# A change to a kernel

A Trainium2 kernel in raw Bass. Each change is traced through the code before it is run; then its result is given, and at the end why.

## The inputs

From the reference program:

~~~python
D_MODEL = 1024
BATCH = 1
SEQ = 256
DEPTH = 1
HEAD_DIM = 64
QBLOCK = 128
EPS = 1e-5
SWA_HEADS = 8
SWA_KV_HEADS = 2
SWA_WINDOW = 128
DIFF_HEADS = 4
NSA_HEADS = 8
NSA_KV_HEADS = 2
CMP_BLOCK = 32
CMP_STRIDE = 16
CMP_HIDDEN = 256
SEL_BLOCK = 64
SEL_TOPN = 16
SEL_QCHUNK = 32
NSA_WINDOW = 512
BRANCH_WIDTH = 512
N_BRANCHES = 3
N_EXPERTS = 32
TOP_K = 4
D_EXPERT = D_MODEL
SWIGLU_LIMIT = 7.0
SWIGLU_ALPHA = 1.702
MOE_BLOCK = 128
A_Q = SWA_HEADS * HEAD_DIM
A_KV = SWA_KV_HEADS * HEAD_DIM
B_QK = DIFF_HEADS * 2 * HEAD_DIM
B_V = DIFF_HEADS * 2 * HEAD_DIM
C_Q = NSA_HEADS * HEAD_DIM
C_KV = NSA_KV_HEADS * HEAD_DIM
NSA_GATES = NSA_HEADS * 3
MERGE_GATES = N_BRANCHES * D_MODEL
IN_SPLITS = (A_Q, A_KV, A_KV, B_QK, B_QK, B_V, C_Q, C_KV, C_KV, C_KV, C_KV, C_KV, C_KV, NSA_GATES, MERGE_GATES)
IN_WIDTH = sum(IN_SPLITS)
DEPTH_2 = 2
GRID_W = 64
CTX_LEN = 256
N_MOD = 9
D_FF = 2816
NA_HEADS = 8
NA_HEAD_DIM = 64
NA_WIDTH = NA_HEADS * NA_HEAD_DIM
NA_KH = 8
NA_KW = 16
def setup_inputs(seed=0):
    out = dict(first_inputs(seed))
    for name, value in second_inputs(seed + 1).items():
        if name != "x":
            out[name + "_2"] = value
    return out
def setup_inputs(seed=0):
    import zlib
    import numpy as np
    out = dict(_drawn_inputs(seed))
    spreads = {}
    factors = {'b_in': 3.574,
     'sinks': 7.095,
     'diff_lambda': 5.343,
     'cmp_pos': 5.94,
     'cmp_b1': 8.0,
     'cmp_b2': 8.0,
     'router_b': 3.652,
     'exp_b1': 8.0,
     'exp_b2': 8.0,
     'mod_b_2': 3.183,
     'norm_g_2': 3.962,
     'na_rpb_2': 8.0,
     'final_g_2': 2.865}
    for name, (base, spread) in spreads.items():
        noise = np.random.default_rng([zlib.crc32(name.encode()), seed]).standard_normal(out[name].shape)
        drawn = base * np.exp(spread * noise) if base else spread * noise
        out[name] = jnp.asarray(drawn.astype(out[name].dtype))
    for name, factor in factors.items():
        out[name] = (out[name] * factor).astype(out[name].dtype)
    return out
~~~

## The kernel

This version passes the check below. Parts that the changes do not touch are left out, as marked.

~~~python
from contextlib import ExitStack
import numpy as np
import concourse.bass as bass
from concourse import mybir
ALU = mybir.AluOpType
ACT = mybir.ActivationFunctionType
F32 = mybir.dt.float32
F32R = mybir.dt.float32r
BF16 = mybir.dt.bfloat16
I32 = mybir.dt.int32
AX_X = mybir.AxisListType.X
P = 128
D = 1024
T = 256
DC = D // P
TB = T // P
EPS1, EPS2 = 1e-5, 1e-6
# ... lines 18 to 25 left out
N_MOD = 9
# ... lines 27 to 36 left out
RING2, HIGHS = 8, 4
FFN_PASSES = ((0, 8), (8, 8), (16, 6))
FFNS = [(0, 0), (0, 1), (1, 0), (2, 0), (3, 0)]
CAP = 64
ROUNDS = -(-T // CAP)
PAIRS = N_EXPERTS // 2
# ... lines 43 to 66 left out
MODS = [(1, 0, g, 1) for g in range(6)] + [(2, layer, g, 2 if (layer, g) < (0, 5) else 1)
# ... lines 68 to 79 left out
PLACE_USES = [MOE_PLACES.count(q) for q in range(4)]
OVER_UNITS = ("gate0", "up0", "gate0_turn", "up0_turn", "down0", "result", "resultb")
OVER_PLACES = (0, 1, 2, 3, 0, 2, 1)
OVER_SLOTS, OVER_SIGNALS = 12, 9
OVER_AT = [0, 1, 2, 3, 4, 5, 6, 7, 16, 17, 18, 19]
MOE_USES = [PAIRS * PLACE_USES[q] + OVER_PLACES.count(q) for q in range(4)]
# ... lines 86 to 94 left out
class Plan:
# ... lines 96 to 101 left out
        self.place, self.landing, self.before = [], [], []
        self.since_mods = 0
        self.holder, self.times, self.places = {}, {}, RING1
        self.split_at, self.split_no = [], {}
# ... lines 106 to 115 left out
    def unit(self, name, n=1):
        self.units[name] = self.n_units
        self.n_units += n
# ... lines 119 to 124 left out
        before = self.n_mod_slots
# ... lines 126 to 148 left out
    def mod_slots(self, n):
        for _ in range(n):
            block_, layer, g, _ = MODS[self.n_mod_slots // 4]
# ... lines 152 to 156 left out
def make_plan():
# ... lines 158 to 209 left out
    p.moe_unit, p.moe_slot, p.moe_signals = p.n_units, len(p.stream), p.n_slot_signals
# ... lines 211 to 219 left out
    p.after_moe = p.n_units
    p.n_units = p.moe_unit + 4 * max(MOE_USES)
    p.unit("norm2")
    for e, (f, _) in enumerate(FFNS):
        if e >= 2:
            p.unit(f"norm{(7, 8, 10)[e - 2]}")
            p.since_mods = -2
        for ab in range(2):
            for n, (c0, nc_) in enumerate(FFN_PASSES):
                p.gemm(f"ffn{e}_{'ab'[ab]}{n}", "ffn_w13", f, DC, ab * FF + c0 * P, nc_ * P, 2,
                       mods_every=2, mods_end=len(MODS), split=True)
        if e < 2:
            p.unit(f"norm{4 + e}")
        p.gemm(f"ffn{e}_out", "ffn_w2", f, FC, 0, D, 2, mods_every=2, mods_end=len(MODS), split=True)
        assert e < 3 or p.n_mod_slots == 4 * len(MODS)
        if e == 1:
            p.gemm("even_qk", "even_w_in", 0, DC, 0, D, 2, split=True)
            p.gemm("even_vu", "even_w_in", 0, DC, D, D, 2, split=True)
            p.unit("norm6")
            p.gemm("even_ctx", "even_w_in", 0, DC, 512, D, 2, split=True)
# ... lines 240 to 249 left out
            p.gemm("even_out", "even_w_out", 0, DC, 0, D, 2)
        if e == 3:
            p.unit("norm9")
            for n in range(3):
                p.gemm(f"conv{n}", "conv_w_in", 0, DC, n * D, D, 2, split=True)
            p.gemm("conv_out", "conv_w_out", 0, DC, 0, D, 2)
# ... lines 256 to 269 left out
PLAN = make_plan()
U = PLAN.units
N_NORMS = 12
NORM_AFTER = {1: "w_out", 5: "ffn0_out", 7: "even_out", 8: "ffn2_out", 9: "ffn3_out", 10: "conv_out",
              11: "ffn4_out"}
ADDS = ["w_out", "ffn0_out", "ffn1_out", "even_out", "ffn2_out", "ffn3_out", "conv_out", "ffn4_out"]
NORM_SHIFT = {4: (0, 0, 1), 5: (0, 1, 0), 6: (0, 1, 1), 7: (0, 2, 0), 8: (1, 0, 0), 9: (1, 1, 0), 10: (1, 2, 0),
# ... lines 277 to 282 stand in the diff
    return sum(4 if in_parts(m) else m != 3 for m in range(n))
class Steps:
    def __init__(self, eng, sem):
        self.eng, self.sem, self.n, self.per_turn, self.turn, self.first = eng, sem, 0, 0, None, 0
# ... lines 287 to 291 left out
    def link(self, ins):
        self.done(ins)
        self.settle()
# ... lines 295 to 299 left out
def build(nc, ins, out):
    with ExitStack() as ctx:
# ... lines 302 to 304 left out
        def sem(name):
            if name not in sems:
                sems[name] = ctx.enter_context(nc.semaphore(name))
            return sems[name]
# ... lines 309 to 314 left out
        xT = sb("xT", [P, DC, T])
        hT_at = -(-nc.sbuf_base // 32) * 32
        hT = sb("hT", [P, DC, T])
        rstd = sb("rstd", [P, 2, T])
# ... lines 319 to 321 left out
        mod2 = sb("mod2", [P, 2, N_MOD, DC, 2])
        mod_sums = sb("mod_sums", [P, MOD_SUMS, D])
        stats = sb("stats", [P, 4, len(ATT), 4])
        small = sb("small", [P, 704])
# ... lines 326 to 330 left out
        def vec(name, *dims):
            at, width = VEC_AT[name]
            v = vecs[:, at:at + width]
            return v
# ... lines 335 to 337 left out
        ident, ones, before = const("ident"), const("ones"), const("before")
# ... lines 339 to 361 left out
        cT = area(0, DC, T)
# ... lines 363 to 390 left out
        h_nat_high, h_nat_low = rounded("h_nat_high", [P, TB, D]), rounded("h_nat_low", [P, TB, D])
        xg = rounded("xg", [P, DC, 2, 2 * CAP])
        hid = [rounded(f"hid{e}", [P, DC, 2, CAP]) for e in range(2)]
        sel = rounded("sel", [P, TB, 2, CAP])
# ... lines 395 to 399 left out
        w_high = sb_at("w_high", [P, HIGHS, SLOT], F32R, ring_at + 4 * RING2 * SLOT)
# ... lines 401 to 406 left out
        psum_full = sem("psum_full")
        psum_free = [sem(f"psum_free{i}") for i in range(4)]
        dve_steps = sem("dve_steps")
        def unit(u):
            return psum[:, u % 4, :]
        def open_unit(pe, u, turn=None, per_turn=0, free=None):
            n = u // 4
            if turn is not None:
                pe.wait_ge((free or psum_free)[u % 4], turn * (per_turn // 4) + n)
            elif n:
                pe.wait_ge((free or psum_free)[u % 4], n)
        def await_unit(eng, u, turn=None, per_turn=0, full=None):
            eng.wait_ge(full or psum_full, u + 1 if turn is None else turn * per_turn + (u + 1))
        def await_freed(eng, u, turn=None, per_turn=0, free=None):
            n = u // 4 + 1
            eng.wait_ge((free or psum_free)[u % 4], n if turn is None else turn * (per_turn // 4) + n)
        def await_slot(pe, s):
            pe.wait_ge(landed[PLAN.place[s]], 16 * PLAN.landing[s])
        def await_release(eng, s):
            kind, n = PLAN.released[s]
            eng.wait_ge({"slots": slots_used, "units": psum_full, "mods": sem("mod_slots_used")}[kind], n)
        def slot_ap(s, rows=2, cols=D):
            return ring[:, PLAN.place[s], 0:rows * cols].rearrange("p (k n) -> p k n", k=rows)
        def high_ap(m, cols):
# ... lines 431 to 439 stand in the diff
            return v.rearrange("p b (k n) -> p b k n", k=per_bank)
# ... lines 441 to 448 left out
        class Turn:
            def __init__(self, turn, experts, columns, full_base, free_base, signals, gathers, x):
# ... lines 451 to 453 left out
                self.full, self.used, self.free = (psum_full, slots_used, psum_free) if not x else \
# ... lines 455 to 462 left out
            def unit(self, name):
                return psum[:, self.place(name), :]
            def await_unit(self, eng, name):
                eng.wait_ge(self.full, self.full_base + (self.number(name) + 1))
            def await_freed(self, eng, name):
                eng.wait_ge(self.free[self.place(name)], self.free_base[self.place(name)] + (self.use(name) + 1))
            def open_unit(self, eng, name):
                eng.wait_ge(self.free[self.place(name)], self.free_base[self.place(name)] + self.use(name))
            def free_unit(self, ins_, name):
                ins_.then_inc(self.free[self.place(name)], 1)
# ... lines 473 to 487 left out
        def first_turn(i, experts=None):
            return Turn(i, experts or (i * 2, i * 2 + 1), i * 2, i * TURN_UNITS + PLAN.moe_unit,
                        [i * PLACE_USES[q] + PLAN.moe_unit // 4 for q in range(4)], PLAN.moe_signals, i, "")
# ... lines 491 to 516 left out
        def many(eng):
            eng.wait_ge(sem("count_ready"), 1)
            return eng.value_load(route_ints[0:1, 0:1], min_val=0, max_val=T)
# ... lines 520 to 523 left out
        def _(sp):
# ... lines 525 to 530 left out
            sp.dma_start(xT[:, :, :], ins["xT"].rearrange("(k p) t -> p k t", p=P)).then_inc(sem("x_landed"), 16)
# ... lines 532 to 539 left out
            with sp.If(many(sp) > CAP):
                sp.wait_ge(psum_full, PLAN.after_moe)
# ... lines 542 to 544 left out
            for part in range(H_PARTS):
                two = slice(2 * part, 2 * part + 2)
                sp.wait_ge(sem("y_parts"), part + 1)
                sp.dma_start(out.rearrange("(k p) t -> p k t", p=P)[:, two, :], hT[:, two, :]).then_inc(
# ... lines 549 to 551 left out
        def _(pool):
# ... lines 553 to 556 left out
            pool.wait_ge(sem("x_ready"), 7)
# ... lines 558 to 560 left out
        def _(act):
# ... lines 562 to 564 left out
            act.activation(cs[:, :], vec("c"), ACT.Silu).then_inc(sem("cond_ready"), 1)
            act.activation(cs2[:, :, :], vec("cond2").rearrange("p (k s) -> p k s", s=2), ACT.Silu).then_inc(
                sem("cond_ready"), 1)
            def norm(n, src, squares):
                if n in NORM_AFTER:
                    name = NORM_AFTER[n]
                    for part in range(4):
                        two = slice(2 * part, 2 * part + 2)
                        if part % 2 == 0:
                            act.wait_ge(sem("x_chunks"), 2 * ADDS.index(name) + part // 2 + 1)
                        else:
                            await_freed(act, U[name] + part // 2)
                        act.activation(squares[:, two, :], src[:, two, :], ACT.Square).then_inc(
                            sem("squares_ready"), 1)
                else:
                    act.activation(squares, src, ACT.Square).then_inc(sem("squares_ready"), 1)
                await_freed(act, U[f"norm{n}"])
                act.activation(rstd[:, 1, :], rstd[:, 0, :], ACT.Sqrt).then_inc(sem("root_ready"), 1)
# ... lines 583 to 589 left out
            for b in range(TB):
# ... lines 591 to 593 left out
                act.activation(small[:, 24 * b:24 * b + 24], unit(u)[:, 7 * P:7 * P + 24],
                               ACT.Sigmoid).then_inc(psum_free[u % 4], 1)
            def piece(name, z, dst):
# ... lines 597 to 601 left out
                last.then_inc(psum_free[u % 4], 1)
# ... lines 603 to 614 left out
            last.then_inc(psum_free[U["cmp_hidden"] % 4], 1)
# ... lines 616 to 625 left out
            def exps(s):
# ... lines 627 to 634 left out
                last.then_inc(psum_free[u % 4], 1)
                if kind == "swa":
                    act.activation(stats[:, 3, s, :], stats[:, 3, s, :], ACT.Exp).then_inc(sem("sink_exp"), 1)
            def turned(s):
# ... lines 639 to 642 left out
                act.activation(probsT[:, 0:n], unit(u)[:, 0:n], ACT.Copy).then_inc(psum_free[u % 4], 1)
# ... lines 644 to 656 left out
            act.activation(small[:, 400:408], small[:, 400:408], ACT.Sqrt).then_inc(sem("subln_root"), 1)
            for b in range(3):
                u = U["branch_turn"] + b
                await_unit(act, u)
                act.activation(oT[:, 4 * b:4 * b + 4, :], unit(u).rearrange("p (c t) -> p c t", c=4),
                               ACT.Copy).then_inc(psum_free[u % 4], 1)
            norm(1, xT[:, :, :], hT[:, :, :])
            act.wait_ge(sem("x_ready"), 1)
            act.dma_start(cT, ins["ctxT"].rearrange("(k p) t -> p k t", p=P)).then_inc(sem("ctx_landed"), 16)
# ... lines 666 to 683 left out
            act.activation(gateT[0:N_EXPERTS, :], unit(u)[0:N_EXPERTS, 0:T], ACT.Copy).then_inc(psum_free[u % 4], 1)
# ... lines 685 to 692 left out
            def high(c, *slots):
                for j in slots:
                    c.await_used(act, j - HIGHS)
                    c.await_slot(act, j)
                    act.activation(high_ap(j, D), slot_ap(PLAN.moe_slot + j), ACT.Copy).then_inc(
                        sem("expert_high_ready" + c.x), 1)
            def experts(c, last=False, over=False):
# ... lines 700 to 741 left out
                    gathered(half, c.unit(f"gather{half}"), c.x)
                if not last:
# ... lines 744 to 753 stand in the diff
                        act.wait_ge(full_x, r * ROUND_UNITS + (TURN_UNITS + half + 1))
                        gathered(half, psum[:, 2 + half, :], "_x")
# ... lines 756 to 758 left out
            for part in range(4):
                two = slice(2 * part, 2 * part + 2)
# ... lines 761 to 769 stand in the diff
                    m = highs[0]
                    s = PLAN.split_at[m]
                    cols = PLAN.stream[s][5]
                    if m < HIGHS:
                        await_release(act, moe_end - HIGHS + m)
                    else:
                        await_release(act, PLAN.split_at[m - HIGHS])
# ... lines 777 to 782 stand in the diff
                    if k % 2 == 0:
                        act.wait_ge(sem("h_whole"), H_PARTS * (n - 3) + k // 2 + 1)
                    last = act.activation(h_high[:, k, :], hT[:, k, :], ACT.Identity,
                                          bias=mod2[:, layer, 3 * which, k, t:t + 1])
                    if k % 2 == 1:
                        last.then_inc(sem("h_high_ready"), 1)
# ... lines 789 to 795 stand in the diff
                        await_unit(act, u)
# ... lines 797 to 802 stand in the diff
                    for half in range(2):
                        k = min(4, nc_ - 4 * half)
                        c = c0 + 4 * half
                        await_freed(act, U[name] + half)
                        act.activation(m_high[:, c:c + k, :], hm[:, c:c + k, :], ACT.Copy).then_inc(
                            sem("m_high_ready"), 1)
# ... lines 809 to 815 stand in the diff
                half, blk = r % 2, r // 2
                act.dma_start(rpb[64 * half:64 * half + 64, 8 * blk:8 * blk + 8, :],
                              ins["rpb"][:, :, (7 - r) * GRID_W:(7 - r + ROWS) * GRID_W]).then_inc(
                    sem("rpb_landed"), 16)
            def norm_ctx():
                act.wait_ge(sem("ctx_landed"), 16)
                norm(4, cT, hT[:, :, :])
                split_h(4)
            def norm_tokens():
                norm(5, xT[:, :, :], hT[:, :, :])
                split_h(5)
# ... lines 827 to 838 stand in the diff
            act.dma_start(pool_band, ins["pool_band"]).then_inc(sem("band_landed"), 16)
            norm(6, cT, hT[:, :, :])
            split_h(6)
            projected("even_ctx", (z2k[:, :, T:2 * T], 1.0), (z2v[:, :, T:2 * T], 1.0))
            for n in range(2):
                u = U["na_vturn"] + n
                await_unit(act, u)
                act.activation(vnat2[:, 2 * n:2 * n + 2, :], unit(u).rearrange("p (b c) -> p b c", b=2),
                               ACT.Copy).then_inc(psum_free[u % 4], 1)
            u = U["pool_map"]
            await_unit(act, u)
            act.activation(pool_mapped, unit(u).rearrange("p (b c) -> p b c", b=2), ACT.Copy).then_inc(
                psum_free[u % 4], 1)
            def na_exps(s):
# ... lines 853 to 859 left out
                last.then_inc(psum_free[u % 4], 1)
            def na_turned(s):
                u = U[f"na_turn{s}"]
                await_unit(act, u)
                act.activation(na_probsT, unit(u), ACT.Copy).then_inc(psum_free[u % 4], 1)
# ... lines 865 to 871 left out
            act.activation(cat[:, 0:4, :], unit(u).rearrange("p (c t) -> p c t", c=4), ACT.Copy).then_inc(
                psum_free[u % 4], 1)
            for n, e in ((7, 2), (8, 3)):
                norm(n, xT[:, :, :], hT[:, :, :])
                split_h(n)
                ffn(e)
            norm(9, xT[:, :, :], hT[:, :, :])
# ... lines 879 to 881 left out
            high_parts(ahead_of("conv2"))
            norm(10, xT[:, :, :], hT[:, :, :])
            split_h(10)
            ffn(4)
            norm(11, xT[:, :, :], hT[:, :, :])
        @block.tensor
        def _(pe):
            def gemm(name, k_chunks, n_chunks, operands, parts_ready=None, halves_last=False):
# ... lines 890 to 894 left out
                def products(k, js):
                    w = slot_ap(slots[k // 2], 2, n_chunks * P)
                    for j in js:
                        mm = pe.matmul(unit(u0 + j // 4)[:, (j % 4) * T:(j % 4 + 1) * T],
                                       w[:, k % 2, (c0 + j) * P:(c0 + j + 1) * P], rhs(k),
                                       start=(k == 0 and j % 2 == 0), stop=(k == k_chunks - 1),
                                       skip_group_check=True)
                        if k == k_chunks - 1 and (j % 4 == 3 or j == n - 1):
                            mm.then_inc(psum_full, 1)
                    if k % 2 == 1 and k != k_chunks - 1 and js[-1] == n - 1:
                        mm.then_inc(slots_used, 1)
                def await_parts(k):
                    if k % 2 == 0:
                        if parts_ready:
                            parts_ready(k)
                        await_slot(pe, slots[k // 2])
                together = k_chunks - 4 if halves_last else k_chunks
                for k in range(together):
                    await_parts(k)
                    products(k, range(n))
                for half in range(2):
                    for k in range(together, k_chunks):
                        if half == 0:
                            await_parts(k)
                        products(k, range(4 * half, 4 * half + 4))
            def split_gemm(name, k_chunks, n_chunks, high, low, parts_ready=None, halves_last=False):
                slots, u0 = PLAN.slots[name], U[name]
                def products(k, half):
                    s = slots[k // 2]
                    wh, wl = high_ap(PLAN.split_no[s], n_chunks * P), low_ap(s, n_chunks * P)
                    for j in range(4 * half, min(4 * half + 4, n_chunks)):
                        dst = unit(u0 + half)[:, (j % 4) * T:(j % 4 + 1) * T]
                        cols = slice(j * P, (j + 1) * P)
                        first, last = k == 0 and j % 2 == 0, k == k_chunks - 1
                        pe.matmul(dst, wh[:, k % 2, cols], high[:, k, :], start=first, stop=False,
                                  skip_group_check=True)
                        pe.matmul(dst, wh[:, k % 2, cols], low[:, k, :], start=False, stop=False,
                                  skip_group_check=True)
                        mm = pe.matmul(dst, wl[:, k % 2, cols], high[:, k, :], start=False, stop=last,
                                       skip_group_check=True)
                    if last:
                        mm.then_inc(psum_full, 1)
                    if half == 1 and k % 2 == 1 and not last:
                        mm.then_inc(slots_used, 1)
                def await_parts(k):
                    if k % 2 == 0:
# ... lines 941 to 950 stand in the diff
                for half in range(2):
                    for k in range(together, k_chunks):
                        if half == 0:
                            await_parts(k)
                        products(k, half)
            def after_norm(n):
                return lambda k: pe.wait_ge(sem("h_parts"), H_PARTS * (n - 3) + k // 2 + 1)
            def mod_sum(n):
# ... lines 959 to 967 left out
                mm.then_inc(psum_full, 1)
            def mod_sums_of(name):
                for n in PLAN.mods_after[name]:
                    mod_sum(n)
            def norm(n, squares):
                u = U[f"norm{n}"]
                open_unit(pe, u)
                for k in range(DC):
                    if k % 2 == 0 and (k == 0 or in_parts(n)):
                        pe.wait_ge(sem("squares_ready"), squares_before(n) + k // 2 + 1)
                    mm = pe.matmul(unit(u)[:, 0:T], ones, squares[:, k, :], start=(k == 0), stop=(k == DC - 1))
                    if n == 2:
                        mm = pe.matmul(unit(u)[:, 512:512 + T], mod_sums[:, 0, k * P:(k + 1) * P], squares[:, k, :],
                                       start=(k == 0), stop=(k == DC - 1))
                mm.then_inc(psum_full, 1)
            def h_rhs(k):
                return hT[:, k, :]
            pe.wait_ge(sem("consts_landed"), 16)
            norm(0, hT)
# ... lines 987 to 997 left out
            for b in range(TB):
# ... lines 999 to 1002 left out
                mm.then_inc(psum_full, 1)
            def piece(name):
# ... lines 1005 to 1008 left out
                for k in range(DC):
                    for j in range(2):
                        mm = pe.matmul(unit(u)[:, j * T:(j + 1) * T], w[:, k, j * P:(j + 1) * P], hT[:, k, :],
                                       start=(k == 0 and j == 0), stop=(k == DC - 1), skip_group_check=True)
                mm.then_inc(psum_full, 1)
# ... lines 1014 to 1026 left out
            mm.then_inc(psum_full, 1)
            hidden = small[:, 64:192].rearrange("p (m f c) -> p m f c", m=2, f=2)
            w2 = vec("cmp_w2").rearrange("p (m f c) -> p m f c", m=2, f=2)
# ... lines 1030 to 1041 left out
            mm.then_inc(psum_full, 1)
# ... lines 1043 to 1054 left out
            mm.then_inc(psum_full, 1)
            piece("zpiece3")
            pe.wait_ge(sem("cmp_probs"), 1)
            for b in range(TB):
# ... lines 1059 to 1062 left out
                mm.then_inc(psum_full, 1)
            def scores(s):
# ... lines 1065 to 1073 left out
                mm.then_inc(psum_full, 1)
            def turn(s):
# ... lines 1076 to 1084 left out
                mm.then_inc(psum_full, 1)
            def apply(s):
# ... lines 1087 to 1097 left out
                mm.then_inc(psum_full, 1)
# ... lines 1099 to 1108 left out
            mm.then_inc(psum_full, 1)
# ... lines 1110 to 1122 left out
            for br in range(3):
# ... lines 1124 to 1129 left out
                mm.then_inc(psum_full, 1)
# ... lines 1131 to 1141 left out
            for k in range(DC):
                if k % 2 == 0:
                    pe.wait_ge(sem("h1_parts"), k // 2 + 1)
                for b in range(TB):
                    mm = pe.transpose(unit(U["h_turn"] + b)[:, k * P:(k + 1) * P], hT[:, k, b * P:(b + 1) * P], ident)
                    if k == DC - 1:
                        mm.then_inc(psum_full, 1)
# ... lines 1149 to 1154 left out
            mm.then_inc(psum_full, 1)
# ... lines 1156 to 1164 left out
            pe.matmul(unit(u)[:, 2 * E:3 * E], ones, mask[:, E:2 * E], start=False, stop=True).then_inc(psum_full, 1)
# ... lines 1166 to 1170 left out
            mm.then_inc(psum_full, 1)
            await_freed(pe, u)
            pe.wait_ge(sem("b2_landed"), 16)
            for k in range(DC):
# ... lines 1175 to 1179 left out
                if k % 4 == 3:
                    mm.then_inc(psum_full, 1)
            for name in PLAN.pads:
                open_unit(pe, U[name])
                pe.matmul(unit(U[name])[:, 0:E], before, mask[:, 0:E], start=True, stop=True).then_inc(psum_full, 1)
# ... lines 1185 to 1196 left out
            for half in range(2):
                open_unit(pe, U["gather"] + half)
                gather(unit(U["gather"] + half), half).then_inc(psum_full, 1)
            pe.wait_ge(sem("xg_ready"), 2)
            for half in range(2):
                pe.sem_inc(psum_free[2 + half], 1)
            def experts(c, last=False, over=False):
# ... lines 1204 to 1220 left out
                def turn_rows(name, of, rows, e=None):
# ... lines 1222 to 1224 left out
                    for k in range(DC):
                        mm = pe.matmul(u[:, k * CAP:(k + 1) * CAP], moe_buf(rows)[:, k * P:(k + 1) * P], const("fold"),
# ... lines 1227 to 1254 left out
                def gathers_taken():
                    pe.wait_ge(sem("xg_ready" + c.x), c.gathers * 2 + 4)
                    for half in range(2):
                        pe.sem_inc(c.free[MOE_PLACES[MU[f"gather{half}"]]], 1)
# ... lines 1259 to 1274 left out
                gather_next()
                down(1, range(DC), 20)
# ... lines 1277 to 1288 stand in the diff
                    pe.wait_ge(sem("sel_ready_x"), r * (PAIRS + 1) + 1)
                    for half in range(2):
# ... lines 1291 to 1293 left out
                    for half in range(2):
                        pe.sem_inc(free_x[2 + half], 1)
                rounds_loop(pe, before_pairs, experts)
                for q in range(4):
                    pe.wait_ge(free_x[q], 1 + ROUND_USES[q] * (ROUNDS - 1))
            pe.sem_inc(psum_full, U["norm2"] - PLAN.after_moe)
            for q in range(4):
                if MOE_USES[q] < max(MOE_USES):
                    pe.sem_inc(psum_free[q], max(MOE_USES) - MOE_USES[q])
            norm(2, hT)
            def ffn(e, normed, norm_between=None):
                for ab in range(2):
                    for n, (c0, nc_) in enumerate(FFN_PASSES):
                        split_gemm(f"ffn{e}_{'ab'[ab]}{n}", DC, nc_, h_high, h_low,
                                   after_norm(normed) if (ab, n) == (0, 0) else None)
                        mod_sums_of(f"ffn{e}_{'ab'[ab]}{n}")
                if norm_between is not None:
                    norm(norm_between, hT)
                split_gemm(f"ffn{e}_out", FC, DC, m_high, m_low,
                           lambda k: pe.wait_ge(sem("ffn_hidden"), 6 * e + k // 4 + 1), halves_last=True)
                mod_sums_of(f"ffn{e}_out")
            ffn(0, 3, 4)
            ffn(1, 4, 5)
            split_gemm("even_qk", DC, DC, h_high, h_low, after_norm(5))
            split_gemm("even_vu", DC, DC, h_high, h_low)
            norm(6, hT)
# ... lines 1320 to 1322 left out
            for n in range(2):
# ... lines 1324 to 1330 left out
                mm.then_inc(psum_full, 1)
            await_freed(pe, U["even_vu"] + 1)
            pw = vec("pool_w").rearrange("p (g n) -> p g n", g=4)
# ... lines 1334 to 1339 left out
            mm.then_inc(psum_full, 1)
# ... lines 1341 to 1348 left out
            mm.then_inc(psum_full, 1)
            def na_scores(s):
# ... lines 1351 to 1357 left out
                mm.then_inc(psum_full, 1)
# ... lines 1359 to 1362 left out
            for s in range(len(NA_STEPS)):
# ... lines 1364 to 1373 left out
                mm.then_inc(psum_full, 1)
# ... lines 1375 to 1382 left out
                mm.then_inc(psum_full, 1)
# ... lines 1384 to 1390 left out
            mm.then_inc(psum_full, 1)
# ... lines 1392 to 1406 left out
        def _(dve):
# ... lines 1408 to 1413 left out
            def free(ins_, u):
                ins_.then_inc(psum_free[u % 4], 1)
            def finish(ins_, u, done):
                free(ins_, u)
                await_freed(dve, u)
                dve.sem_inc(sem(done), 1)
            dve.wait_ge(sem("vecs_landed"), 16)
            dve.wait_ge(sem("cond_ready"), 2)
            def mod_slot(i):
                n, pair = divmod(i, 4)
                block_, layer, g, conds = MODS[n]
# ... lines 1425 to 1445 left out
                if pair == 3:
                    dve.sem_inc(sem("mod_partials"), 1)
            def modulation(n):
                block_, layer, g, conds = MODS[n]
# ... lines 1450 to 1471 left out
            def root(n, eps):
# ... lines 1473 to 1475 left out
                dve.wait_ge(sem("root_ready"), n + 1)
                link(dve.reciprocal(rstd[:, 0, :], rstd[:, 1, :]))
            def norm(n, src, dst, scale, shift, eps):
                root(n, eps)
                parts(n, src, dst, scale, shift)
# ... lines 1481 to 1547 left out
            dve.tensor_tensor(small[:, 192:196], unit(u)[:, 30:128:32], vec("cmp_b1"), ALU.add).then_inc(
# ... lines 1549 to 1651 left out
            dve.tensor_scalar(small[:, 400:408], small[:, 400:408], 1.0 / P, EPS1, ALU.mult, ALU.add).then_inc(
# ... lines 1653 to 1737 left out
            dve.sem_inc(sem("gates_ready"), 1)
# ... lines 1739 to 1785 left out
            def low(c, *slots):
                for j in slots:
                    dve.wait_ge(sem("expert_high_ready" + c.x), c.turn * TURN_SLOTS + (j + 1))
                    dve.tensor_tensor(low_ap(PLAN.moe_slot + j, D), slot_ap(PLAN.moe_slot + j),
                                      high_ap(j, D).bitcast(F32), ALU.subtract).then_inc(
# ... lines 1791 to 1796 left out
            def experts(c, steps, last=False, over=False):
# ... lines 1798 to 1826 left out
                def add_over():
                    acc_to_x(steps.link)
                    for k in range(DC):
# ... lines 1830 to 1832 left out
                        last = dve.scalar_tensor_tensor(xT[:, k, :], c.unit(name)[:, (k % 4) * T:(k % 4 + 1) * T],
                                                        mod1[:, 5, k:k + 1], xT[:, k, :], ALU.mult, ALU.add)
# ... lines 1835 to 1853 left out
                low(c, 22, 23)
                if not last:
# ... lines 1856 to 1861 stand in the diff
                steps.leave(PAIRS)
            for k in range(DC):
                gain = vec("final1")[:, k:k + 1]
                last = dve.tensor_scalar(mod_sums[:, 0, k * P:(k + 1) * P], ones, gain, gain, ALU.mult, ALU.mult)
# ... lines 1866 to 1872 stand in the diff
                for name in ("result", "resultb"):
                    over_turn().await_freed(dve, name)
                dve.memset(acc, 0.0).then_inc(sem("acc_cleared"), 1)
                dve.wait_ge(sem("acc_cleared"), 1)
                dve.scalar_tensor_tensor(place2[:, :, 0:E], busiest[:, None, :].broadcast_to([P, TB, E]), -float(CAP),
                                         place2[:, :, 0:E], ALU.mult, ALU.add).then_inc(sem("busiest_shifted"), 1)
                dve.wait_ge(sem("busiest_shifted"), 1)
                def before_pairs(r):
                    dve.tensor_scalar(place2[:, :, 0:E], place2[:, :, 0:E], -float(CAP), None, ALU.add).then_inc(
# ... lines 1882 to 1885 left out
                def later(c, last=False):
# ... lines 1887 to 1889 left out
                rounds_loop(dve, before_pairs, later)
                acc_to_x(lambda last: last.then_inc(sem("x_final"), 1))
                dve.wait_ge(sem("x_final"), 1)
# ... lines 1893 to 1911 stand in the diff
                    if s in PLAN.split_no:
                        m, cols = PLAN.split_no[s], PLAN.stream[s][5]
                        dve.wait_ge(sem("w_high_ready"), m + 1)
                        dve.tensor_tensor(low_ap(s, cols), slot_ap(s, 2, cols), high_ap(m, cols).bitcast(F32),
                                          ALU.subtract).then_inc(sem("w_split"), 1)
                    elif mods_done[0] < len(PLAN.mod_at) and PLAN.mod_at[mods_done[0]] == s:
# ... lines 1918 to 1923 stand in the diff
            def ffn(e, layer, which, between=None):
                t = FFNS[e][1]
                for n in range(len(FFN_PASSES)):
# ... lines 1927 to 1933 stand in the diff
                        dst = hm[:, c0 + 4 * half:c0 + 4 * half + k, :]
# ... lines 1935 to 1940 stand in the diff
                        dve.wait_ge(sem("m_high_ready"), 6 * e + 2 * n + half + 1)
                        dve.tensor_tensor(m_low[:, c:c + k, :], hm[:, c:c + k, :],
                                          m_high[:, c:c + k, :].bitcast(F32), ALU.subtract).then_inc(
                            sem("ffn_hidden"), 1)
                    modulations_of(f"ffn{e}_b{n}")
                if between:
                    between()
                low_parts(ahead_of(f"ffn{e}_out"))
                finish(*add_to((xT, cT)[t], U[f"ffn{e}_out"], mod2[:, layer, 3 * which + 2, :, t]), "x_ready")
                modulations_of(f"ffn{e}_out")
            parts(3, xT, hT, gain3, mod2[:, 0, 0, :, 0])
            dve.wait_ge(sem("root_ready"), 4)
            link(dve.reciprocal(small[:, 0:T], small[:, T:2 * T]))
            for k in range(DC):
                last = dve.scalar_tensor_tensor(xT[:, k, :], xT[:, k, :], vec("final1")[:, k:k + 1], small[:, 0:T],
                                                ALU.mult, ALU.mult)
            link(last)
            ffn(0, 0, 0, lambda: norm2(4, 0, 0, 1))
            ffn(1, 0, 0, lambda: norm2(5, 0, 1))
            low_parts(ahead_of("even_qk"))
            low_parts(ahead_of("even_vu"))
            norm2(6, 0, 1, 1)
            low_parts(ahead_of("even_ctx"))
            u = U["pool_out"]
            await_unit(dve, u)
            for g in range(4):
                last = dve.tensor_scalar(cat[:, 4 + g, :], unit(u)[:, g * T:(g + 1) * T],
                                         vec("pool_scale")[:, g:g + 1], None, ALU.mult)
            free(last, u)
# ... lines 1970 to 1981 left out
            for s in range(len(NA_STEPS)):
# ... lines 1983 to 1987 left out
                link(dve.reciprocal(stats[:, 2, s, 0:2], stats[:, 2, s, 0:2]))
                await_unit(dve, u)
                free(dve.tensor_tensor(na_o[:, blk, P * pair:P * pair + P].rearrange("p (h d) -> p h d", h=2),
# ... lines 1991 to 2058 left out
def kernel(**inputs):
# ... lines 2060 to 2082 left out
    vec = {
# ... lines 2084 to 2122 left out
~~~

## The check

Each version is built for the chip and then run in the instruction-level simulator with its race detector on. The run must end, and the outputs must be finite and agree with the reference within bounds. A version can fail by a data race, a semaphore race, a deadlock, NaN or inf, wrong values, a read of memory that it has not written, or a refusal by the build. The simulator fills memory that was never written with NaN and refuses most reads of bytes that still belong to an earlier tile. The race detector takes semaphore waits and drains, with what follows from them, as order. Queue order serves between TensorE's matmuls and transposes, except in the row-tile case below; on another engine it does not order a compute instruction's write after an earlier compute instruction's read, whatever the distance. It also counts as data races, when nothing orders them, two engines on one PSUM bank and 32-partition quadrant, reads included; two matmuls from different row tiles of one tiling mode into one bank and quadrant; and two Pool instructions in which different Q7 cores both read or both write the same 16 partitions, the cores being counted from each operand's start partition. A wait on an engine's compute instruction covers its earlier compute instructions. Most reads of SBUF or PSUM bytes last written under another tensor's name are refused, padding included.

## Change 1, to the kernel above

~~~diff
--- before.py
+++ after.py
@@ -277,6 +277,7 @@
               3: (0, 0, 0)}
 H_PARTS = 4
 BOUNDARY = 2
+BEFORE_NORM = set(NORM_AFTER.values()) | {"ffn1_out"}
 def in_parts(n):
     return n in NORM_AFTER or n == 2
 def squares_before(n):
@@ -431,9 +432,9 @@
             return w_high[:, m % HIGHS, 0:2 * cols].rearrange("p (k n) -> p k n", k=2)
         def low_ap(s, cols):
             return w_low[:, PLAN.place[s], 0:2 * cols].rearrange("p (k n) -> p k n", k=2)
-        def ahead_of(name):
+        def ahead_of(name, most=HIGHS):
             last = PLAN.slots[name][-1]
-            later = [s for s in PLAN.split_at if s > last][:BOUNDARY if name in NORM_AFTER.values() else HIGHS]
+            later = [s for s in PLAN.split_at if s > last][:BOUNDARY if name in BEFORE_NORM else most]
             return (later[-1] if later else last) + 1
         def four_chunks(bank_pair, per_bank, cols):
             v = bank_pair.rearrange("p (b n) -> p b n", b=2)[:, :, 0:per_bank * cols]
@@ -744,10 +745,11 @@
                     high(c, *NEXT_SLOTS)
                 rows("down1", "y_rows1", 1.0 / ALPHA)
             high(first_turn(0), 0, 1, 2)
+            most = many(act)
             with act.Fori(0, PAIRS) as i:
                 experts(first_turn(i))
             experts(over_turn(), over=True)
-            with act.If(many(act) > CAP):
+            with act.If(most > CAP):
                 act.wait_ge(psum_full, PLAN.after_moe)
                 def before_pairs(r):
                     for half in range(2):
@@ -761,9 +763,6 @@
                 if part % 2 == 0:
                     over_turn().await_freed(act, "result" + "b" * (part // 2))
                 act.activation(hT[:, two, :], xT[:, two, :], ACT.Square).then_inc(sem("squares_ready"), 1)
-            act.wait_ge(sem("both_sums"), 1)
-            act.activation(rstd[:, 1, :], rstd[:, 0, :], ACT.Sqrt).then_inc(sem("root_ready"), 1)
-            act.activation(small[:, T:2 * T], small[:, 0:T], ACT.Sqrt).then_inc(sem("root_ready"), 1)
             highs = [0]
             def high_parts(until):
                 while highs[0] < len(PLAN.split_at) and PLAN.split_at[highs[0]] < until:
@@ -777,6 +776,10 @@
                     await_slot(act, s)
                     act.activation(high_ap(m, cols), slot_ap(s, 2, cols), ACT.Copy).then_inc(sem("w_high_ready"), 1)
                     highs[0] += 1
+            high_parts(PLAN.split_at[BOUNDARY])
+            act.wait_ge(sem("both_sums"), 1)
+            act.activation(rstd[:, 1, :], rstd[:, 0, :], ACT.Sqrt).then_inc(sem("root_ready"), 1)
+            act.activation(small[:, T:2 * T], small[:, 0:T], ACT.Sqrt).then_inc(sem("root_ready"), 1)
             def split_h(n):
                 layer, which, t = NORM_SHIFT[n]
                 for k in range(DC):
@@ -789,7 +792,7 @@
             def ffn(e, before_out=None):
                 for n, (c0, nc_) in enumerate(FFN_PASSES):
                     name = f"ffn{e}_a{n}"
-                    high_parts(ahead_of(name))
+                    high_parts(ahead_of(name, HIGHS - 1))
                     for half in range(2):
                         u = U[name] + half
                         k = min(4, nc_ - 4 * half)
@@ -797,6 +800,7 @@
                         act.activation(hm[:, c0 + 4 * half:c0 + 4 * half + k, :],
                                        unit(u)[:, 0:k * T].rearrange("p (c t) -> p c t", c=k),
                                        ACT.Silu).then_inc(psum_free[u % 4], 1)
+                    high_parts(ahead_of(name))
                 for n, (c0, nc_) in enumerate(FFN_PASSES):
                     name = f"ffn{e}_b{n}"
                     high_parts(ahead_of(name))
@@ -809,7 +813,6 @@
                 if before_out:
                     before_out()
                 high_parts(ahead_of(f"ffn{e}_out"))
-            high_parts(PLAN.split_at[BOUNDARY])
             split_h(3)
             act.wait_ge(sem("x_ready"), 2)
             for r in range(ROWS):
@@ -827,12 +830,13 @@
             ffn(0, norm_ctx)
             ffn(1, norm_tokens)
             def projected(name, *parts):
-                high_parts(ahead_of(name))
+                high_parts(ahead_of(name, HIGHS - 1))
                 for half, (dst, scale) in enumerate(parts):
                     u = U[name] + half
                     await_unit(act, u)
                     act.activation(dst, unit(u).rearrange("p (c t) -> p c t", c=4), ACT.Copy, scale=scale).then_inc(
                         psum_free[u % 4], 1)
+                high_parts(ahead_of(name))
             projected("even_qk", (z2q, HD ** -0.5), (z2k[:, :, 0:T], 1.0))
             projected("even_vu", (z2v[:, :, 0:T], 1.0), (z2u, 1.0))
             act.wait_ge(sem("x_ready"), 4)
@@ -941,10 +945,13 @@
                         pe.wait_ge(sem("w_split"), PLAN.split_no[slots[k // 2]] + 1)
                         if parts_ready:
                             parts_ready(k)
+                await_parts(0)
                 for half in range(2):
                     open_unit(pe, u0 + half)
+                    for k in range(2):
+                        products(k, half)
                 together = k_chunks - 4 if halves_last else k_chunks
-                for k in range(together):
+                for k in range(2, together):
                     await_parts(k)
                     for half in range(2):
                         products(k, half)
@@ -1277,12 +1284,13 @@
                 gathers_taken()
                 result(0, False)
                 result(1, True)
+            most = many(pe)
             with pe.Fori(0, PAIRS) as i:
                 experts(first_turn(i))
             experts(over_turn(), over=True)
-            for q in range(4):
-                pe.wait_ge(psum_free[q], PLAN.moe_unit // 4 + MOE_USES[q])
-            with pe.If(many(pe) > CAP):
+            with pe.If(most > CAP):
+                for q in range(4):
+                    pe.wait_ge(psum_free[q], PLAN.moe_unit // 4 + MOE_USES[q])
                 pe.sem_inc(full_x, TURN_UNITS)
                 pe.sem_inc(used_x, TURN_SIGNALS)
                 def before_pairs(r):
@@ -1856,6 +1864,7 @@
                     low(c, *NEXT_SLOTS)
                 add_result()
             low(first_turn(0), 0, 1, 2)
+            most = many(dve)
             with dve.Fori(0, PAIRS) as i:
                 steps.enter(i, 6)
                 experts(first_turn(i), steps)
@@ -1866,7 +1875,7 @@
             link(last)
             link(dve.tensor_scalar(mod_sums[:, 0, :], mod_sums[:, 0, :], 1.0 / D, None, ALU.mult))
             experts(over_turn(busiest_expert(dve)), steps, over=True)
-            with dve.If(many(dve) > CAP):
+            with dve.If(most > CAP):
                 for q in range(4):
                     dve.sem_inc(free_x[q], 1)
                 steps_x = Steps(dve, sem("dve_steps_x"))
@@ -1893,19 +1902,6 @@
             for name in ("result", "resultb"):
                 over_turn().await_freed(dve, name)
             dve.sem_inc(sem("x_ready"), 1)
-            gain3 = small[:, 696:696 + DC]
-            link(dve.tensor_tensor(gain3, vec("final1"), mod2[:, 0, 1, :, 0], ALU.mult))
-            u = U["norm2"]
-            await_unit(dve, u)
-            link(dve.tensor_scalar(small[:, 0:T], unit(u)[:, 0:T], 1.0 / D, EPS1, ALU.mult, ALU.add))
-            free(dve.scalar_tensor_tensor(rstd[:, 0, :], small[:, 0:T], EPS2, unit(u)[:, 512:512 + T], ALU.mult, ALU.add), u)
-            await_freed(dve, u)
-            dve.sem_inc(sem("both_sums"), 1)
-            dve.wait_ge(sem("root_ready"), 3)
-            link(dve.reciprocal(rstd[:, 0, :], rstd[:, 1, :]))
-            def norm2(n, layer, which, t=0):
-                norm(n, (xT[:, :, :], cT)[t], hT[:, :, :], mod2[:, layer, 3 * which + 1, :, t],
-                     mod2[:, layer, 3 * which, :, t], EPS2)
             lows, mods_done, at = [0], [4 * L1_MODS], [moe_end]
             def low_parts(until):
                 for s in range(at[0], until):
@@ -1918,6 +1914,20 @@
                         mod_slot(mods_done[0])
                         mods_done[0] += 1
                 at[0] = max(at[0], until)
+            gain3 = small[:, 696:696 + DC]
+            link(dve.tensor_tensor(gain3, vec("final1"), mod2[:, 0, 1, :, 0], ALU.mult))
+            low_parts(PLAN.split_at[BOUNDARY - 1] + 1)
+            u = U["norm2"]
+            await_unit(dve, u)
+            link(dve.tensor_scalar(small[:, 0:T], unit(u)[:, 0:T], 1.0 / D, EPS1, ALU.mult, ALU.add))
+            free(dve.scalar_tensor_tensor(rstd[:, 0, :], small[:, 0:T], EPS2, unit(u)[:, 512:512 + T], ALU.mult, ALU.add), u)
+            await_freed(dve, u)
+            dve.sem_inc(sem("both_sums"), 1)
+            dve.wait_ge(sem("root_ready"), 3)
+            link(dve.reciprocal(rstd[:, 0, :], rstd[:, 1, :]))
+            def norm2(n, layer, which, t=0):
+                norm(n, (xT[:, :, :], cT)[t], hT[:, :, :], mod2[:, layer, 3 * which + 1, :, t],
+                     mod2[:, layer, 3 * which, :, t], EPS2)
             def modulations_of(name):
                 for n in PLAN.mods_after[name]:
                     modulation(n)
@@ -1927,7 +1937,7 @@
                     low_parts(ahead_of(f"ffn{e}_a{n}"))
                     modulations_of(f"ffn{e}_a{n}")
                 for n, (c0, nc_) in enumerate(FFN_PASSES):
-                    low_parts(ahead_of(f"ffn{e}_b{n}"))
+                    low_parts(ahead_of(f"ffn{e}_b{n}", HIGHS - 1))
                     for half in range(2):
                         k = min(4, nc_ - 4 * half)
                         u = U[f"ffn{e}_b{n}"] + half
@@ -1935,6 +1945,7 @@
                         await_freed(dve, U[f"ffn{e}_a{n}"] + half)
                         await_unit(dve, u)
                         free(dve.tensor_tensor(dst, chunks(u, k), dst, ALU.mult), u)
+                    low_parts(ahead_of(f"ffn{e}_b{n}"))
                     for half in range(2):
                         k = min(4, nc_ - 4 * half)
                         c = c0 + 4 * half
~~~

### Trace

1. The diff, in order:
- `BEFORE_NORM` is new: the names in `NORM_AFTER` plus `ffn1_out`. `ahead_of` gains `most`.
- ACT: `most = many(act)` is hoisted above the `Fori`.
- ACT: `high_parts(PLAN.split_at[BOUNDARY])` moves ahead of the two square roots after `both_sums`. It touches w_high slots 0 and 1.
- ACT: `ffn` a-passes and `projected` go 3 parts ahead, then 4 after evacuation.
- PE: `split_gemm` runs k=0,1 of half 0, then opens half 1.
- PE: `many` is hoisted, and the four `psum_free` waits move inside `If`.
- DVE: `many` is hoisted, `low_parts` is defined earlier and run before norm2's evacuation, and b-passes go 3 then 4 ahead.

2. Does `BEFORE_NORM` starve a consumer? After `ffn1_out` only two parts are split ahead. `projected("even_qk")` on ACT and `low_parts(ahead_of("even_qk"))` on DVE supply the rest, through and past that gemm's last slot. Modulation slots between them sit in left-out lines. Nothing printed stalls.

3. Does hoisting `many` block? It waits for `count_ready >= 1` and loads `route_ints[0:1, 0:1]` into a register. The increment is in left-out lines. Nothing printed shows it depending on the expert loop; `many(sp)` is untouched. The read stays behind the same wait.

4. ACT's early `high_parts`. For m=0,1 (`m < HIGHS`) it performs `await_release(act, moe_end - HIGHS + m)`, then `await_slot`, then writes w_high[m]. The release wait moves with the write, so an expert's last use of that w_high slot is still awaited. Neither MoE slot releases nor landings need the square roots that now follow. DVE's `low_parts(split_at[1] + 1)` waits `w_high_ready >= 1`, then 2, both given before ACT waits on `both_sums`. No cycle appears.

5. Could that early DVE walk reach a `mod_slot` and overwrite `mod_sums[:, 0]`, which PE's norm2 reads? The range ends just after the second split slot. ffn0's gemms ask `mods_every=2` with `since_mods` not lowered before them; the placing lines are left out, so whether a modulation slot falls between the two cannot be settled.

6. `split_gemm`. `await_parts(0)` waits for the weights and h part. Half 0: open, k=0 with start on j=0 and j=2, then k=1. Half 1: the same, and `slots_used` increments at k=1. The loop then runs k=2..7 for DC=8, or 2..17 then 18..21 by halves for FC=22. Each k and half is issued once; start flags still lead each bank. With nc_=6, half 1 has j=4,5. This holds.

7. ACT at 3 then 4 ahead. The fourth part needs the release of the gemm's own last slot. ACT's evacuation already waits for the gemm, and PE needs no later split part to finish it. DVE in a b-pass now frees the unit before asking for the fourth part. No circular wait follows.

8. PE's removed waits. Before, every path met
`pe.wait_ge(psum_free[q], PLAN.moe_unit // 4 + MOE_USES[q])`
for all q, and then
`pe.sem_inc(psum_full, U["norm2"] - PLAN.after_moe)` and
`pe.sem_inc(psum_free[q], max(MOE_USES) - MOE_USES[q])`.
Now, when `most <= CAP`, only a register branch stands between the over turn and these increments.

9. Are the increments nonzero? MOE_USES is 16 x PLACE_USES[q] plus the over counts. `OVER_PLACES = (0,1,2,3,0,2,1)` gives 2,2,2,1. The sum is 16 x something + 7, which is 3 mod 4, while 4 x max is 0 mod 4. The uses therefore cannot all be equal: at least one `psum_free[q]` receives an increment. Taking `after_moe` as the end of those units, the `psum_full` padding is 1 mod 4, so at least 1.

10. Can the `psum_full` padding come early? The over turn's last units are `result` and `resultb`; their matmuls carry completion increments. The Trainium skill's PSUM page says a sequencer-only increment may fire once earlier instructions are dispatched, with the matmul still in flight. DVE's `add_over` reads `c.unit(name)`, and `await_unit` there is a count on `self.full`, which is `psum_full` for `x = ""`. With one unit of padding landing before `resultb` completes, the threshold for `resultb` can be met by the padding. The old wait on `psum_free` proved all units finished and drained first.

11. Can the `psum_free` padding come early? `result` is at place 2 and `resultb` at place 1. ACT waits `over_turn().await_freed(act, "result" + "b" * (part // 2))` before squaring xT, and DVE waits for the same frees before `x_ready`. If place 1 or 2 is below the maximum, PE's padding can satisfy that wait before DVE has added the result.
If PLACE_USES were all equal, only place 3 would be padded, by 1. Its over unit `up0_turn` is presumably consumed before PE obtains the hidden rows for `down0`; then this half would be harmless. MOE_PLACES is left out, so this half depends on unseen numbers; step 10 does not depend on them.

12. Does a later PE line restore the order? `norm(2, hT)` opens its unit and waits on `squares_ready`, but both come after the increments. Inside the taken branch the moved waits precede them, so only the untaken branch is exposed. The over turn exists to take the busiest expert's surplus, which makes the untaken branch the likely one, though the counts are not printed. The over turn's last PE lines are also partly left out; a wait there covering the result frees is not visible.

13. Weighing. Data accesses of the reordered split work keep their waits. The exposed point is PE's padding of `psum_full`, and perhaps that of `psum_free` (step 11), now unordered with the frees of the last MoE units and with waits that count them. A wait there can be met by a different increment, ahead of any wrong square or PSUM read that would follow. The forecast is a semaphore race, tempered by the unseen branch value and over-turn tail.

Verdict before the run: it fails with a semaphore race (chance of passing: 27 in 100).

### Result

The version failed with a semaphore race.

~~~text
SemaphoreRace: PE (I-6289) increments semaphore 113:psum_full from 343 to 376 and is not ordered after DVE (I-17606)'s wait for it >= 342, which can be met by PE (I-5320) (incremented it to 342) and also by this update: on hardware the wait may pass after either.
~~~

## Trying a fix

Step 10 found it: PE's 33-unit padding of `psum_full`, 343 to 376, is unordered after DVE's wait for 342 and I-5320. Dedenting the four `psum_free` waits supplies that order on both paths and also covers step 11's `psum_free` padding; a `psum_full` wait would not.

~~~diff
--- before.py
+++ after.py
@@ -1289,7 +1289,7 @@
                 experts(first_turn(i))
             experts(over_turn(), over=True)
+            for q in range(4):
+                pe.wait_ge(psum_free[q], PLAN.moe_unit // 4 + MOE_USES[q])
             with pe.If(most > CAP):
-                for q in range(4):
-                    pe.wait_ge(psum_free[q], PLAN.moe_unit // 4 + MOE_USES[q])
                 pe.sem_inc(full_x, TURN_UNITS)
                 pe.sem_inc(used_x, TURN_SIGNALS)
~~~

Every path now waits for all four unit places to be freed, so both paddings follow the consumers' waits and the frees that they count. The consumers free these units without needing `norm(2, hT)`, so no cycle appears. The hoisted `many` stays. The remaining risk is a fault hidden behind the first: the early `low_parts` may meet a modulation slot, or the three-then-four split order may stall. The printed waits speak against a stall. Chance of passing: 77 in 100.

The patched version passed the check.

The run confirms that the four waits, back ahead of the `If`, order the `psum_full` padding; it was not run on a chip. The patch cures the fault with more order than needed, and takes back the moved waits: PE can no longer start norm2's first matmuls before `resultb` is freed. A narrower wait was possible for the reported fault: a PE wait for `psum_full` to reach `PLAN.after_moe`, ahead of its padding, would order that padding after the increments that DVE's wait counts. It would not cover the `psum_free` padding, which is the sense in which the try says that a `psum_full` wait would not do. That version was not run.

## Why change 1 failed

The deciding rule is the PSUM page's: a sequencer instruction's increment such as `pe.sem_inc`, with no wait or drain ahead of it that covers them, says nothing of the completion of the matmuls before it. Before the change, the four `psum_free` waits stood ahead of it on every path. A unit is freed only after it has been read, so DVE's waits had already passed. By that page a chip could be harmed: DVE could read PSUM before the result is complete, or collide with PE on the bank (not run).

The trace in hindsight. The forecast was right, and for the real cause. Steps 8 to 10 decided it, and step 9's "1 mod 4, so at least 1" agrees with the actual 33. Step 10 took `resultb` as its example; the wait that the message names is likely the one for `result`, and the mechanism is the same. Step 11's `psum_free` doubt rested on left-out `MOE_PLACES`. The padding of 33 is 2 x 16 + 1, so the `PLACE_USES` are not all equal and step 11's harmless case does not hold; whether place 1 or 2 is among the short ones is still not shown. The patched version waits ahead of that padding too, so its pass does not say whether the padding raced. Steps 2, 3 and 5 also leaned on left-out lines; the patched version keeps their changes and passes. Step 12's unseen over-turn tail is settled by the message: no wait there orders the padding after DVE's wait.

To carry over. When a wait is moved into a conditional branch, list the bare semaphore increments that follow on the path not taken. Check that each is still ordered after every wait on another engine that its value could meet, or after the increments which that wait counts.
